# A change to a kernel

A Trainium2 kernel in Tile. Each change is traced through the code before it is run; then its result is given, and at the end why.

## The inputs

From the reference program:

~~~python
D_MODEL = 1024
BATCH = 1
SEQ = 256
DEPTH = 2
GRID_W = 64
CTX_LEN = 256
MIX = D_MODEL
D_A = MIX // 2
D_B = MIX // 2
D_C = MIX // 2
D_D = MIX // 2
CONV_A = 31
CONV_B = 4
CONV_C = 3
PAD_A = (CONV_A // 2, CONV_A // 2)
PAD_B = (2, 1)
PAD_C = (1, 1)
LRU_BLOCK = 128
N_LRU_BLOCKS = D_B // LRU_BLOCK
LRU_C = 8.0
HEAD_DIM = 64
N_HEADS_D = D_D // HEAD_DIM
WIN_H = 8
WIN_W = 16
N_EXPERTS = 16
N_GROUPS = 4
EXPERTS_PER_GROUP = N_EXPERTS // N_GROUPS
TOP_K = 2
D_FF = 512
EPS = 1e-6
N_EVEN = (DEPTH + 1) // 2
N_ODD = DEPTH // 2
kernel_name = 'hybrid_conv_lru_shortconv_natten_moe_dit'
_drawn_inputs = setup_inputs
def setup_inputs(seed: int = 0) -> dict:
    key = jax.random.key(seed)
    ks = jax.random.split(key, 32)
    D = D_MODEL
    def nrm(k, shape, s):
        return jax.random.normal(k, shape, jnp.float32) * s
    a_base = jax.random.uniform(ks[17], (N_EVEN, 2, D_B), jnp.float32, 0.9, 0.999) ** (1.0 / LRU_C)
    b_lambda = jnp.log(a_base) - jnp.log1p(-a_base)
    return {
        'x': nrm(ks[0], (BATCH, SEQ, D), 1.0),
        'c': nrm(ks[1], (BATCH, D), 1.0),
        'ctx': nrm(ks[2], (BATCH, CTX_LEN, D), 1.0),
        'c_ctx': nrm(ks[3], (D,), 1.0),
        'ada_w': nrm(ks[4], (DEPTH, D, 6 * D), 0.5 * D ** -0.5),
        'ada_b': nrm(ks[5], (DEPTH, 6 * D), 0.01),
        'norm_mix_g': 1.0 + nrm(ks[6], (DEPTH, D), 0.05),
        'norm_ffn_g': 1.0 + nrm(ks[7], (DEPTH, D), 0.05),
        'w_out': nrm(ks[8], (DEPTH, MIX, D), MIX ** -0.5),
        'ab_w_in': nrm(ks[9], (N_EVEN, D, 2 * D_A + 2 * D_B), D ** -0.5),
        'a_dw_w': nrm(ks[10], (N_EVEN, CONV_A, D_A), CONV_A ** -0.5),
        'a_dw_b': nrm(ks[11], (N_EVEN, D_A), 0.01),
        'a_ln_g': 1.0 + nrm(ks[12], (N_EVEN, D_A), 0.05),
        'a_ln_b': nrm(ks[13], (N_EVEN, D_A), 0.01),
        'b_conv_w': nrm(ks[14], (N_EVEN, CONV_B, D_B), CONV_B ** -0.5),
        'b_conv_b': nrm(ks[15], (N_EVEN, D_B), 0.01),
        'b_gate_w': nrm(ks[16], (N_EVEN, 2, 2, N_LRU_BLOCKS, LRU_BLOCK, LRU_BLOCK), LRU_BLOCK ** -0.5),
        'b_gate_b': nrm(ks[18], (N_EVEN, 2, 2, D_B), 0.01),
        'b_lambda': b_lambda,
        'cd_w_in': nrm(ks[19], (N_ODD, D, 3 * D_C + 3 * D_D), D ** -0.5),
        'c_conv_w': nrm(ks[20], (N_ODD, CONV_C, D_C), CONV_C ** -0.5),
        'd_rpb': nrm(ks[21], (N_ODD, N_HEADS_D, 2 * WIN_H - 1, 2 * WIN_W - 1), 0.1),
        'router_w': nrm(ks[22], (D, N_EXPERTS), D ** -0.5),
        'router_bias': nrm(ks[23], (N_EXPERTS,), 0.01),
        'moe_w_gate': nrm(ks[24], (DEPTH, N_EXPERTS, D, D_FF), D ** -0.5),
        'moe_w_up': nrm(ks[25], (DEPTH, N_EXPERTS, D, D_FF), D ** -0.5),
        'moe_w_down': nrm(ks[26], (DEPTH, N_EXPERTS, D_FF, D), D_FF ** -0.5),
        'final_g': 1.0 + nrm(ks[27], (D,), 0.05),
    }
def setup_inputs(seed=0):
    import zlib
    import numpy as np
    out = dict(_drawn_inputs(seed))
    spreads = {}
    factors = {'a_dw_b': 8.0, 'a_ln_g': 4.336, 'a_ln_b': 8.0, 'b_gate_b': 24.83, 'd_rpb': 34.16}
    for name, (base, spread) in spreads.items():
        noise = np.random.default_rng([zlib.crc32(name.encode()), seed]).standard_normal(out[name].shape)
        drawn = base * np.exp(spread * noise) if base else spread * noise
        out[name] = __import__('jax').numpy.asarray(drawn.astype(out[name].dtype))
    for name, factor in factors.items():
        out[name] = (out[name] * factor).astype(out[name].dtype)
    return out
~~~

## The kernel

This version passes the check below. Parts that the changes do not touch are left out, as marked.

~~~python
from collections import deque
from contextlib import ExitStack
import concourse.bass as bass
from concourse import mybir
F32 = mybir.dt.float32
F32R = mybir.dt.float32r
BF = mybir.dt.bfloat16
I32 = mybir.dt.int32
AF = mybir.ActivationFunctionType
OP = mybir.AluOpType
AX = mybir.AxisListType
D = 1024
SEQ = 256
CTX = 256
NE = 16
FF = 512
# ... lines 17 to 25 stand in the diff
        self.pool, self.c, self.live, self.high = pool, 0, 0, 0
    def _get(self, dt):
        self.c += 1
        self.live += 1
        self.high = max(self.high, self.live)
        return self.pool.tile([128, 2048], dt, name=f"s{self.c}", tag="slot", bufs=NSLOT)
    def get(self):
        return self._get(F32)
    def getr(self):
        return self._get(F32R)
    def put(self, *ts):
        self.live -= len(ts)
class Feeder:
    def __init__(self, nc, slots):
        self.nc, self.sl = nc, slots
        self.todo, self.loaded, self.ready = deque(), deque(), deque()
        self.max_raw, self.max_ready = 4, 2
    def add(self, src, inner):
        self.todo.append((src, inner))
    def load(self):
        while self.todo and len(self.loaded) < self.max_raw:
            src, inner = self.todo.popleft()
            t = self.sl.get()
            self.nc.sync.dma_start(t.rearrange("p (k f) -> p k f", f=inner), src)
            self.loaded.append(t)
    def split(self, n):
        nc = self.nc
        while len(self.ready) < n and (self.loaded or self.todo):
# ... lines 54 to 60 left out
            self.ready.append((hi, lo))
            self.load()
    def get(self):
        self.split(max(1, self.max_ready))
        return self.ready.popleft()
    def done(self, pair):
        self.sl.put(*pair)
def backbone_kernel(tc, x, c, ctx, c_ctx, ada_w, ada_b, norm_mix_g, norm_ffn_g, w_out,
                    ab_w_in, a_dw_w, a_dw_b, a_ln_g, a_ln_b, b_conv_w, b_conv_b, b_gate_w, b_gate_b, b_lambda,
                    cd_w_in, c_conv_w, d_rpb, router_w, router_bias, moe_w_gate, moe_w_up, moe_w_down, final_g,
                    out, dbg=None):
# ... lines 72 to 74 left out
        psum = es.enter_context(tc.tile_pool(name="psum", bufs=1, space=bass.MemoryType.PSUM))
        dram = es.enter_context(tc.tile_pool(name="dram", bufs=1, space=bass.MemoryType.DRAM))
        _body(tc, nc, pool, psum, dram, locals())
def _body(tc, nc, pool, psum, dram, a):
    dbg = a["dbg"] or {}
    V, S, G, T, Q = nc.vector, nc.scalar, nc.gpsimd, nc.tensor, nc.sync
    MARKS.clear()
    def mark(label, ins):
        MARKS.append((label, ins.ins.name))
# ... lines 84 to 89 stand in the diff
        return psum.tile([128, 512], F32, name="ps", tag="ps", bufs=8)
    def tmp(n=512, dt=F32):
        return pool.tile([128, 512], dt, name="tmp", tag="tmp", bufs=NTMP)[:, :n]
# ... lines 93 to 102 stand in the diff
                    compare_op=OP.not_equal, fill=1.0)
    identr = pool.tile([128, 128], F32R, name="identr")
    V.tensor_copy(identr, ident)
    onesm = pool.tile([128, 128], F32, name="onesm")
    G.memset(onesm, 1.0 / 512.0)
    half = pool.tile([128, 1], F32, name="half")
    G.memset(half, -0.5)
    def ada_unit(layer, t, k):
        s = sl.get()
        Q.dma_start(s, a["ada_w"][layer, 128 * k:128 * k + 128, 2048 * t:2048 * (t + 1)])
# ... lines 113 to 119 stand in the diff
        for r in range(2):
# ... lines 121 to 154 stand in the diff
    T.transpose(pc[:, :16], CR[:16, :128], ident[:16, :16])
    S.activation(condT[:, :, 0], pc[:, 0:8], AF.Silu)
    S.activation(condT[:, :, 1], pc[:, 8:16], AF.Silu)
    def ada_mm(pa, s, k):
        for j in range(4):
            r = T.matmul(pa[32 * j:32 * j + 32], condT[:, k], s[:, 512 * j:512 * j + 512], start=k == 0, stop=k == 7)
        sl.put(s)
        return r
    class Ada:
        def __init__(self, layer, t):
            self.layer, self.t, self.k, self.pa, self.q = layer, t, 0, None, deque()
        def load(self, n=1):
            for _ in range(n):
                k = self.k + len(self.q)
                if k < 8:
                    self.q.append(ada_unit(self.layer, self.t, k))
        def step(self, n=1):
            for _ in range(n):
                if self.k == 8:
                    return
                if not self.q:
# ... lines 176 to 183 stand in the diff
                    mark(f"ada{self.layer}{self.t}", r)
                    self.finish()
# ... lines 186 to 193 stand in the diff
                GF = tmp()
                for j in range(2):
                    for r in range(2):
# ... lines 197 to 199 left out
                    V.scalar_tensor_tensor(rows, rows, 1.0, GF[32 * j:32 * j + 2], OP.add, OP.mult)
    ss = pool.tile([128, 8], F32, name="ss")
    rs = pool.tile([128, 4], F32, name="rs")
# ... lines 203 to 226 stand in the diff
        SHs.append(SH)
# ... lines 228 to 237 stand in the diff
        nT = [sl.getr() for _ in range(4)]
        for k in range(8):
            pt = bank()
            for i in range(4):
                o = D * (i % 2) + 128 * k
                T.transpose(pt[:, 128 * i:128 * i + 128], xr[i // 2][:, o:o + 128], ident)
            t = tmp()
            for r in range(2):
                hs = slice(256 * r, 256 * r + 256)
                if r == 0:
                    V.tensor_scalar(t[:, hs], pt[:, hs], SC[:, k, r:r + 1], SH[:, k, r:r + 1], OP.mult, OP.add)
                else:
                    S.activation(t[:, hs], pt[:, hs], AF.Identity, scale=SC[:, k, r:r + 1], bias=SH[:, k, r:r + 1])
            hi, lo = xhl(nT, k)
            S.activation(hi, t, AF.Copy)
            (V if k % 2 else G).tensor_tensor(lo, t, hi.bitcast(F32), OP.subtract)
        sl.put(*xr)
        return nT
    def split_to(dst_hi, dst_lo, src, eng=G):
        S.activation(dst_hi, src, AF.Copy)
# ... lines 258 to 278 stand in the diff
    NSP8 = pool.tile([128, 8], F32, name="NSP8")
    w8 = pool.tile([128, 4, 8], F32, name="w8")
    lam = PRT[:, prow["b_lam"]:prow["b_lam"] + 8]
    S.activation(w8[:, 0], lam, AF.Abs)
    S.activation(w8[:, 0], w8[:, 0], AF.Exp, scale=-1.0)
# ... lines 284 to 297 left out
    def proj(nT, wp, col):
        whi = wp[0].rearrange("p (k f) -> p k f", f=256)
        wlo = wp[1].rearrange("p (k f) -> p k f", f=256)
        pt = bank()
        m = 0
        for k in range(8):
            xh, xl = xhl(nT, k)
            ch = whi[:, k, 128 * col:128 * col + 128]
            cl = wlo[:, k, 128 * col:128 * col + 128]
            for l, r in ((ch, xh), (ch, xl), (cl, xh)):
                ins = T.matmul(pt, l, r, start=m == 0, stop=m == 23)
                m += 1
        mark("proj", ins)
        return pt
    pend = deque(Ada(l, t) for l, t in ((0, 1), (0, 2), (1, 0), (1, 1), (1, 2)))
    def ada_fill(n):
        for _ in range(n):
            if pend:
                pend[0].step()
                if pend[0].k == 8:
                    pend.popleft()
    def seg(ap):
        return ap.rearrange("p (s t) -> p s t", s=2)
    gwt = sl.get()
    gw = gwt.rearrange("p (d g n j) -> p d g n j", d=2, g=2, n=4)
    vl = sl.get()
    for h in range(2):
        wp = feed.get()
        if h == 0:
            Q.dma_start(gw, a["b_gate_w"][0].rearrange("d g n k j -> k d g n j"))
        for col in range(2):
# ... lines 329 to 333 left out
            acc = seg(vl[:, 512 * g:512 * g + 512])
# ... lines 335 to 337 left out
                    V.tensor_scalar(acc, ub[:, :, 0:256], w, param("b_conv_b", g), OP.mult, OP.add)
# ... lines 339 to 342 left out
    def lru_gates(d):
        rg[d], iv[d], th[d] = sl.get(), sl.get(), sl.get()
        for g in range(4):
            s_ = slice(512 * g, 512 * g + 512)
            for q in range(2):
                pt = bank()
                T.matmul(pt, gw[:, d, q, g], vl[:, s_], start=True, stop=True)
                S.activation((rg, iv)[q][d][:, s_], pt, AF.Sigmoid, bias=param("b_gate_b", 8 * d + 4 * q + g))
            S.activation(th[d][:, s_], rg[d][:, s_], AF.Tanh, scale=SP8[:, 4 * d + g:4 * d + g + 1])
            V.tensor_tensor(iv[d][:, s_], iv[d][:, s_], vl[:, s_], OP.mult)
    def lru_coeff(d):
        for g in range(4):
            s_ = slice(512 * g, 512 * g + 512)
            S.activation(rg[d][:, s_], rg[d][:, s_], AF.Exp, scale=NSP8[:, 4 * d + g:4 * d + g + 1])
            a2 = tmp()
            S.activation(a2, rg[d][:, s_], AF.Square)
            V.scalar_tensor_tensor(th[d][:, s_], a2, 1.0, th[d][:, s_], OP.add, OP.mult)
    def lru_scan(d):
        for g in range(4):
            s_ = slice(512 * g, 512 * g + 512)
            S.activation(th[d][:, s_], th[d][:, s_], AF.Sqrt)
            V.tensor_tensor(iv[d][:, s_], iv[d][:, s_], th[d][:, s_], OP.mult)
            y = th[d]
            if d == 0:
                lo, hi = 512 * g, 512 * g + 256
                cs, ls = slice(hi, hi + 256), slice(lo, lo + 256)
                V.tensor_tensor_scan(y[:, cs], rg[d][:, cs], iv[d][:, cs], 0.0, OP.mult, OP.add)
                V.tensor_tensor_scan(y[:, ls], rg[d][:, ls], iv[d][:, ls], y[:, hi + 255:hi + 256], OP.mult, OP.add)
# ... lines 371 to 437 stand in the diff
        s_ = slice(512 * g, 512 * g + 512)
        V.tensor_tensor(th[1][:, s_], th[0][:, s_], th[1][:, s_], OP.add)
        ins = V.tensor_tensor(th[1][:, s_], th[1][:, s_], gg[:, s_], OP.mult)
# ... lines 441 to 446 stand in the diff
        T.matmul(pm, onesm, u2[:, 512 * g:512 * g + 512], start=g == 0, stop=g == 3)
# ... lines 448 to 461 stand in the diff
    for g in range(4):
        s_ = slice(512 * g, 512 * g + 512)
        V.tensor_tensor(u2[:, s_], u2[:, s_], sd, OP.mult)
        ins = S.activation(u2[:, s_], u2[:, s_], AF.Silu, scale=param("a_ln_g", g), bias=param("a_ln_b", g))
        split_to(mT[0][:, s_], mT[2][:, s_], u2[:, s_])
    mark("conformer", ins)
    sl.put(u2)
    dump("mT_hi0", mT[0])
    dump("mT_hi1", mT[1])
    def split_row(A, third):
        hi, lo = tmp(dt=F32R), tmp(dt=F32R)
        S.activation(hi, A[:, third - 1], AF.Copy)
        G.tensor_tensor(lo, A[:, third - 1], hi.bitcast(F32), OP.subtract)
        return hi, lo
    def row_bc(hl, j0, r, nh):
        pb = bank()
        c0 = 32 * (j0 + nh) + r
        pick = identr[:, c0:c0 + 1].broadcast_to([128, 128])
        T.matmul(pb, pick, hl[0], start=True, stop=False)
        T.matmul(pb, pick, hl[1], start=False, stop=True)
# ... lines 482 to 487 stand in the diff
            for nh in range(2):
                S.activation(gb[:, 1024 * r + 512 * nh:1024 * r + 512 * nh + 512], row_bc(hl, 0, r, nh), AF.Copy)
        for kh in khs:
            for nh in range(2):
                hi, lo = wp = feed.get()
                for i in range(ntile):
                    pt = bank()
                    m = 0
                    for k in range(4):
                        xh, xl = m_of(4 * kh + k)
                        xh, xl = xh[:, 128 * i:128 * i + 128], xl[:, 128 * i:128 * i + 128]
                        wh, wl = hi[:, 512 * k:512 * k + 512], lo[:, 512 * k:512 * k + 512]
                        for l, r_ in ((xh, wh), (xh, wl), (xl, wh)):
                            ins = T.matmul(pt, l, r_, start=m == 0, stop=m == 11)
                            m += 1
# ... lines 503 to 509 stand in the diff
        sl.put(gb)
    def add_experts(layer):
        for e in range(NE):
            units = []
            for nm in ("moe_w_gate", "moe_w_up"):
                w = a[nm][layer, e].rearrange("(p k) f -> p k f", p=128)
                units += [(w[:, k0:k0 + 4], 512) for k0 in (0, 4)]
            w = a["moe_w_down"][layer, e].rearrange("(p k) n -> p k n", p=128)
            units += [(w[:, k0:k0 + 2], 1024) for k0 in (0, 2)]
# ... lines 519 to 529 stand in the diff
    G.memset(tri, 1.0)
    G.affine_select(out=tri, in_=tri, pattern=[[1, 128]], base=0, channel_multiplier=-1, compare_op=OP.is_gt, fill=0.0)
# ... lines 532 to 535 left out
    G.affine_select(out=lowm, in_=lowm, pattern=[[1, 4], [-1, 4]], base=0, channel_multiplier=0,
                    compare_op=OP.is_gt, fill=0.0)
# ... lines 538 to 542 left out
    for i in range(4):
        G.memset(RM[:, i, :, 1], 256.0 * (i - 16))
        G.memset(RM[:, i, :, 3], 128.0 * (i - 32))
        G.tensor_copy(RM[:, i, :, 2], pcol[:, 0:1].broadcast_to([128, NE]))
# ... lines 547 to 550 left out
    S.dma_start(RB, a["router_bias"].unsqueeze(0).broadcast_to([128, NE]))
# ... lines 552 to 574 left out
    def ranks(dst, src, ng):
# ... lines 576 to 578 left out
        ot = src.unsqueeze(2).broadcast_to([128, ng, 4, 4])
# ... lines 580 to 584 left out
    def overflow(layer, nt):
        rv = nc.values_load(cnti[0:1, 0:1], min_val=0, max_val=128 * nt)
        with tc.If(rv > 128):
# ... lines 588 to 593 left out
            with tc.For_i(0, NE, 1) as e:
                for q in range(1, nt):
# ... lines 596 to 613 left out
                    for b, nm in ((0, "moe_w_gate"), (1, "moe_w_up")):
                        wsrc = a[nm][layer][bass.ds(e, 1)].rearrange("o (p k) f -> p (o k) f", p=128)
                        for h in range(2):
                            Q.dma_start(w[h].rearrange("p (k f) -> p k f", f=512), wsrc[:, 4 * h:4 * h + 4])
                        for k in range(8):
                            T.matmul(b_[b], xs[:, 128 * k:128 * k + 128], w[k // 4][:, 512 * (k % 4):512 * (k % 4) + 512],
# ... lines 620 to 622 left out
                    for k in range(4):
                        T.transpose(b_[5][:, 128 * k:128 * k + 128], hid[:, k::4], ident)
                    V.tensor_copy(xs[:, 1024:1536], b_[5])
                    wsrc = a["moe_w_down"][layer][bass.ds(e, 1)].rearrange("o (p k) n -> p (o k) n", p=128)
                    for h in range(2):
                        Q.dma_start(w[h].rearrange("p (k f) -> p k f", f=1024), wsrc[:, 2 * h:2 * h + 2])
                    for nh in range(2):
                        for k in range(4):
                            o = 1024 * (k % 2) + 512 * nh
                            T.matmul(b_[2 + nh], xs[:, 1024 + 128 * k:1152 + 128 * k], w[k // 2][:, o:o + 512],
                                     start=k == 0, stop=k == 3)
                        V.tensor_scalar(y[:, 512 * nh:512 * nh + 512], b_[2 + nh], odisp[:, 2:3], None, OP.mult)
# ... lines 635 to 641 stand in the diff
        for i in range(nt):
            rstd(i)
        for r in range(nt // 2):
            for nh in range(2):
                psc, psh = row_bc(hl2, 0, r, nh), row_bc(hl1, 2, r, nh)
                sh = tmp()
# ... lines 648 to 654 stand in the diff
        n_ = nt
        pl = bank()
        for k in range(8):
            pt = bank()
            for i in range(nt):
                o = D * (i % 2) + 128 * k
                T.transpose(pt[:, 128 * i:128 * i + 128], xn[i // 2][:, o:o + 128], ident)
            xt = tmp(128 * nt)
            (V.tensor_copy if k % 2 else S.copy)(xt, pt[:, :128 * nt])
            j = k % 4
            T.matmul(pl[32 * j:32 * j + 32, :128 * nt], RW[:, k], xt, start=k < 4, stop=k >= 4)
        lg = tmp()
        V.tensor_copy(lg[:, :128 * nt], pl[:, :128 * nt])
        sl.put(*xn)
        pl = bank()
        for i in range(nt):
            T.matmul(pl[:, 32 * i:32 * i + 32], lg[:, 128 * i:128 * i + 128], gsum, start=True, stop=True)
        ins = S.activation(score[:, :nt], pl[:, :32 * nt].rearrange("p (t e) -> p t e", t=nt)[:, :, :NE], AF.Sigmoid)
        mark("router", ins)
        dump(f"score{layer}", score)
        se, sc = selt[:, :n_], score[:, :n_]
        V.tensor_tensor(se, sc, RB.unsqueeze(1).broadcast_to([128, n_, NE]), OP.add)
# ... lines 677 to 726 left out
        def xT(e):
            s = sl.getr()
            for k4 in range(2):
                pt = bank()
                for k in range(4):
                    T.transpose(pt[:, 128 * k:128 * k + 128], xgs[:, e % 2, 4 * k4 + k::8], ident)
                S.activation(s[:, 512 * k4:512 * k4 + 512], pt, AF.Copy)
                V.tensor_tensor(s[:, 1024 + 512 * k4:1536 + 512 * k4], pt, s[:, 512 * k4:512 * k4 + 512].bitcast(F32), OP.subtract)
            return s
        def unit(out_, s, wp, k0, m, last):
            hi, lo = wp
            for k in range(4):
# ... lines 739 to 741 left out
                for l, r_ in ((xh, wh), (xh, wl), (xl, wh)):
                    ins = T.matmul(out_, l, r_, start=m == 0, stop=m == last)
                    if m == 0:
                        mark("e%d" % e, ins)
                    m += 1
            return m
        xgt, yt = sl.get(), sl.get()
        xgs, yts = xgt.rearrange("p (b d) -> p b d", b=2), yt.rearrange("p (b d) -> p b d", b=2)
        G.memset(xgt, 0.0)
        dispatch(0)
# ... lines 752 to 757 stand in the diff
                pgu.append(pb)
                m = 0
                for k0 in (0, 4):
                    wp = feed.get()
                    m = unit(pb, s, wp, k0, m, 23)
                    feed.done(wp)
            if e + 1 < NE:
                sn = xT(e + 1)
            sl_ = tmp()
            S.activation(sl_, pgu[0], AF.Silu)
            hd = tmp()
            V.tensor_tensor(hd, sl_, pgu[1], OP.mult)
            ph = bank()
            for k in range(4):
                T.transpose(ph[:, 128 * k:128 * k + 128], hd[:, k::4], ident)
            S.activation(s[:, 0:512], ph, AF.Copy)
# ... lines 774 to 777 left out
            pd0, pd1 = bank(), bank()
            for u_ in range(2):
                hi, lo = wp = feed.get()
                for k in range(2):
                    kk = 2 * u_ + k
                    xh, xl = s[:, 128 * kk:128 * kk + 128], s[:, 1024 + 128 * kk:1024 + 128 * kk + 128]
                    for l, w_ in ((xh, hi), (xh, lo), (xl, hi)):
                        for nh, pb in enumerate((pd0, pd1)):
                            T.matmul(pb, l, w_[:, 1024 * k + 512 * nh:1024 * k + 512 * nh + 512], start=m == 0, stop=m == 11)
                        m += 1
                feed.done(wp)
            y = yts[:, e % 2]
            S.activation(y[:, :512], pd0, AF.Copy, scale=disp[:, e, 2:3])
            V.tensor_scalar(y[:, 512:], pd1, disp[:, e, 2:3], None, OP.mult)
            G.indirect_dma_start(out=YD, out_offset=bass.IndirectOffsetOnAxis(ap=dispi[:, e, 0:1], axis=0),
                                 in_=y, in_offset=None, bounds_check=256 * nt - 1, oob_is_err=False)
            sl.put(s)
            if e + 1 < NE:
                s = sn
        sl.put(xgt, yt)
        if before_tail:
            before_tail()
        overflow(layer, nt)
        hl2 = split_row(A, 2)
        for r in range(nt // 2):
            gb = [row_bc(hl2, 2, r, nh) for nh in range(2)]
            for i in (2 * r, 2 * r + 1):
                ys = sl.get()
                S.dma_start(ys, YD[256 * i:256 * i + 256].rearrange("(p t) d -> p (t d)", t=2))
                V.tensor_tensor(ys[:, :D], ys[:, :D], ys[:, D:], OP.add)
# ... lines 808 to 814 stand in the diff
    Gs = []
    def gb_of(h):
# ... lines 817 to 819 left out
    def cblk(col0):
        for h in range(2):
            feed.add(cdw[:, :, col0 + 256 * h:col0 + 256 * h + 256], 256)
    def prepare_mixer1():
        cblk(2048)
        cblk(1536)
        for kh in range(2):
            feed.add(cdw[:, 4 * kh:4 * kh + 4, 2560:3072], 512)
        for col0 in (1024, 0, 512):
            cblk(col0)
# ... lines 830 to 837 stand in the diff
        S.dma_start(rp0[:NH * 15, 128:159], a["d_rpb"].rearrange("o h r c -> (o h r) c"))
        V.tensor_copy(rp0[:NH * 15, 48:79], rp0[:NH * 15, 128:159][:, ::-1])
        S.dma_start(RP, rp0[:NH * 15, :128])
        wm = rp0[:, 256:320]
        Gs.extend([sl.get(), sl.get()])
        for h in range(NH):
            for s_ in range(2):
                src = RP[15 * h + 5 - s_:15 * h + 6 - s_, 0:1]
                S.dma_start(gb_of(h)[64 * s_:64 * s_ + 64],
                            bass.AP(tensor=src.tensor, offset=src.offset, ap=[[1, 64], [128, 6], [1, 64]]))
        G.memset(wm, 0.0)
        for s_ in range(2):
            m_ = wm[64 * s_:64 * s_ + 64, ::-1]
            G.affine_select(out=m_[:, 0:48], in_=m_[:, 0:48], pattern=[[1, 48]], base=8, channel_multiplier=-1,
                            compare_op=OP.is_ge, fill=-1e30)
            G.affine_select(out=m_[:, 16:64], in_=m_[:, 16:64], pattern=[[-1, 48]], base=7 - 16, channel_multiplier=1,
                            compare_op=OP.is_ge, fill=-1e30)
# ... lines 855 to 862 stand in the diff
    for i in range(4):
        rstd(i)
    nT = norm_T(1, scaled_rows())
    def proj_lat(wp, col):
        whi = wp[0].rearrange("p (k f) -> p k f", f=256)
        wlo = wp[1].rearrange("p (k f) -> p k f", f=256)
        pt = bank()
        for k in range(8):
            o = 1024 * (k % 2)
            x2 = nT[k // 2][:, o:o + 1024].rearrange("p (a t) -> p a t", a=2)[:, :, :256]
            T.matmul(pt.rearrange("p (a t) -> p a t", a=2), whi[:, k, 128 * col:128 * col + 128], x2,
                     start=k == 0, stop=False)
            ins = T.matmul(pt[:, :256], wlo[:, k, 128 * col:128 * col + 128], x2[:, 0], start=False, stop=k == 7)
        mark("plat", ins)
        return pt
    kT, vv, pts = sl.get(), sl.get(), sl.get()
    for h in range(2):
        wp = feed.get()
        for col in range(2):
            pt = proj(nT, wp, col)
            g = 2 * h + col
            S.copy(kT[:, 512 * g:512 * g + 512], pt)
        feed.done(wp)
    qz = sl.get()
    G.memset(qz, 0.0)
    for h in range(2):
        wp = feed.get()
        for col in range(2):
# ... lines 891 to 900 left out
    for kh in range(2):
# ... lines 902 to 909 left out
        feed.done(wp)
    for i in range(4):
        (S.copy if i % 2 else V.tensor_copy)(vv[:, 512 * i:512 * i + 512], pvs[i])
    mT = [sl.getr() for _ in range(2)]
    def mhl(k):
        o = 512 * (k % 4)
        return mT[k // 4][:, o:o + 256], mT[k // 4][:, o + 256:o + 512]
    def attend(h):
        pT = pts[:, 1024 * (h % 2):1024 * (h % 2) + 1024].rearrange("p (t q) -> p t q", t=4)
        for i in range(2):
            ps = bank()
            g = h // 2
            T.matmul(ps, qz[:, 256 * h + 128 * i:256 * h + 128 * i + 128], kT[:, 512 * g:512 * g + 512], start=True, stop=True)
# ... lines 923 to 926 left out
            p_ = tmp()
            S.activation(p_, ps, AF.Exp, bias=mx[:, 0:1], accum_out=mx[:, 1:2])
            V.reciprocal(mx[:, 2:3], mx[:, 1:2])
            V.tensor_scalar(p_, p_, mx[:, 2:3], None, OP.mult)
            pt = bank()
            for kt in range(4):
# ... lines 933 to 940 stand in the diff
                h = 2 * g + hh
                T.matmul(po[64 * hh:64 * hh + 64, :256], vv[:, 512 * kt + 64 * h:512 * kt + 64 * h + 64], pTs[hh][:, kt],
                         start=kt == 0, stop=kt == 3)
        t = tmp(256)
        ins = V.tensor_copy(t, po[:, :256])
# ... lines 946 to 986 stand in the diff
    moe(1, 2)
    for i in range(2):
# ... lines 989 to 995 stand in the diff
    print("slots", sl.high)
_INS = ['x', 'c', 'ctx', 'c_ctx', 'ada_w', 'ada_b', 'norm_mix_g', 'norm_ffn_g', 'w_out', 'ab_w_in', 'a_dw_w', 'a_dw_b',
        'a_ln_g', 'a_ln_b', 'b_conv_w', 'b_conv_b', 'b_gate_w', 'b_gate_b', 'b_lambda', 'cd_w_in', 'c_conv_w', 'd_rpb',
        'router_w', 'router_bias', 'moe_w_gate', 'moe_w_up', 'moe_w_down', 'final_g']
_OUTS = [((1, 256, 1024), 'float32')]
def kernel(**inputs):
# ... lines 1002 to 1008 left out
    for name in _INS:
        v = _np.ascontiguousarray(inputs[name])
        arrays[f"in_{name}_dram"] = v
        args.append(nc.dram_tensor(f"in_{name}_dram", v.shape, _mybir.dt.from_np(v.dtype), kind="ExternalInput").ap())
    for i, (shape, dtype) in enumerate(_OUTS):
        dt = _mybir.dt.from_np(_np.dtype(dtype))
        args.append(nc.dram_tensor(f"out_{i}_dram", shape, dt, kind="ExternalOutput").ap())
# ... lines 1016 to 1019 left out
~~~

## The check

Each version is built for the chip and then run in the instruction-level simulator with its race detector on. The run must end, and the outputs must be finite and agree with the reference within bounds. A version can fail by a data race, a semaphore race, a deadlock, NaN or inf, wrong values, a read of memory that it has not written, or a refusal by the build. The simulator fills memory that was never written with NaN and refuses most reads of bytes that still belong to an earlier tile. Tile gives a tile its slot at its first write; tiles of one tag take their slots in the order in which the code first writes them, while other ready work may be reordered; a deadlock over slots is found when the kernel is built.

## Change 1, to the kernel above

~~~diff
--- before.py
+++ after.py
@@ -17,9 +17,11 @@
 EPS = 1e-6
 NH = 8
 HD = 64
-NSLOT = 19
+NSLOT = 21
 NTMP = 7
 POOL_CONV = (3,)
+ADA_V, ADA_G, ADA_E = 2, 3, 3
+RAW_M0, RAW_M1 = 8, 9
 MARKS = []
 class Slots:
     def __init__(self, pool):
@@ -84,6 +86,10 @@
     def dump(name, ap):
         if name in dbg:
             Q.dma_start(dbg[name], ap.bitcast(F32) if ap.dtype == F32R else ap)
+    def dump_h(name):
+        for r in range(2):
+            if name in dbg:
+                Q.dma_start(dbg[name][:, 2 * r:2 * r + 2], Hs[r].rearrange("p (t d) -> p t d", t=2))
     sl = Slots(pool)
     feed = Feeder(nc, sl)
     def bank():
@@ -93,10 +99,36 @@
     CR = tmp()
     S.dma_start(CR[0:8, :128], a["c"].rearrange("o (k p) -> (o k) p", p=128))
     S.dma_start(CR[8:16, :128], a["c_ctx"].rearrange("(k p) -> k p", p=128))
-    H = pool.tile([128, 4, D], F32, name="H")
-    for i in range(4):
-        src = a["x"][0] if i < 2 else a["ctx"][0]
-        Q.dma_start(H[:, i], src[128 * (i % 2):128 * (i % 2) + 128])
+    Hs = [None, None]
+    def load_h():
+        for r, nm in enumerate(("x", "ctx")):
+            Hs[r] = sl.get()
+            Q.dma_start(Hs[r].rearrange("p (t d) -> p t d", t=2), a[nm][0].rearrange("(t p) d -> p t d", p=128))
+    def Hh(i, nh):
+        o = D * (i % 2) + 512 * nh
+        return Hs[i // 2][:, o:o + 512]
+    def Hi(i):
+        return Hs[i // 2][:, D * (i % 2):D * (i % 2) + D]
+    load_h()
+    PR = tmp()
+    prow = {}
+    V.memset(PR[:, :256], 0.0)
+    n = 0
+    for name, ap in (("gmix", a["norm_mix_g"].rearrange("l (k p) -> (l k) p", p=128)),
+                     ("ada_b0", a["ada_b"][0, 0:2048].rearrange("(k p) -> k p", p=128)),
+                     ("ada_b1", a["ada_b"][1, 0:2048].rearrange("(k p) -> k p", p=128)),
+                     ("a_dw_b", a["a_dw_b"].rearrange("o (k p) -> (o k) p", p=128)),
+                     ("a_ln_g", a["a_ln_g"].rearrange("o (k p) -> (o k) p", p=128)),
+                     ("a_ln_b", a["a_ln_b"].rearrange("o (k p) -> (o k) p", p=128)),
+                     ("b_conv_w", a["b_conv_w"].rearrange("o t (k p) -> (o t k) p", p=128)),
+                     ("b_conv_b", a["b_conv_b"].rearrange("o (k p) -> (o k) p", p=128)),
+                     ("b_gate_b", a["b_gate_b"].rearrange("o d g (k p) -> (o d g k) p", p=128)),
+                     ("b_lam", a["b_lambda"].rearrange("o d (k p) -> (o d k) p", p=128))):
+        S.dma_start(PR[n:n + ap.shape[0], :128], ap)
+        prow[name] = n
+        n += ap.shape[0]
+    S.dma_start(PR[:124, 128:256], a["a_dw_w"].rearrange("o t (k p) -> (o t k) p", p=128))
+    S.dma_start(PR[:12, 256:384], a["c_conv_w"].rearrange("o t (k p) -> (o t k) p", p=128))
     ident = pool.tile([128, 128], F32, name="ident")
     G.memset(ident, 0.0)
     G.affine_select(out=ident, in_=ident, pattern=[[-1, 128]], base=0, channel_multiplier=1,
@@ -113,7 +145,6 @@
         return s
     first = [ada_unit(0, 0, k) for k in range(8)]
     Am = [pool.tile([128, 2, 512], F32, name=f"Am{l}") for l in range(2)]
-    A0 = [None, None]
     def row_params(layer):
         src = a["ada_b"][layer].rearrange("(t j n) -> j t n", t=3, j=4)
         V.memset(Am[layer], 0.0)
@@ -121,34 +152,8 @@
             for j in range(4):
                 p0 = 32 * j + r
                 S.dma_start(Am[layer][p0:p0 + 1], src[j:j + 1, 1:3])
-    def first_third(layer):
-        src = a["ada_b"][layer].rearrange("(t j n) -> j t n", t=3, j=4)
-        A0[layer] = tmp()
-        V.memset(A0[layer], 0.0)
-        for r in range(2):
-            for j in range(4):
-                p0 = 32 * j + r
-                S.dma_start(A0[layer][p0:p0 + 1], src[j:j + 1, 0])
-    first_third(0)
     row_params(0)
     row_params(1)
-    PR = tmp()
-    prow = {}
-    V.memset(PR[:, :128], 0.0)
-    n = 0
-    for name, ap in (("gmix", a["norm_mix_g"].rearrange("l (k p) -> (l k) p", p=128)),
-                     ("a_dw_b", a["a_dw_b"].rearrange("o (k p) -> (o k) p", p=128)),
-                     ("a_ln_g", a["a_ln_g"].rearrange("o (k p) -> (o k) p", p=128)),
-                     ("a_ln_b", a["a_ln_b"].rearrange("o (k p) -> (o k) p", p=128)),
-                     ("b_conv_w", a["b_conv_w"].rearrange("o t (k p) -> (o t k) p", p=128)),
-                     ("b_conv_b", a["b_conv_b"].rearrange("o (k p) -> (o k) p", p=128)),
-                     ("b_gate_b", a["b_gate_b"].rearrange("o d g (k p) -> (o d g k) p", p=128)),
-                     ("b_lam", a["b_lambda"].rearrange("o d (k p) -> (o d k) p", p=128)),
-                     ("c_conv_w", a["c_conv_w"].rearrange("o t (k p) -> (o t k) p", p=128))):
-        S.dma_start(PR[n:n + ap.shape[0], :128], ap)
-        prow[name] = n
-        n += ap.shape[0]
-    S.dma_start(PR[:124, 128:256], a["a_dw_w"].rearrange("o t (k p) -> (o t k) p", p=128))
     condT = pool.tile([128, 8, 32], F32, name="condT")
     V.memset(condT, 0.0)
     pc = bank()
@@ -176,8 +181,6 @@
                     self.load()
                 if self.pa is None:
                     self.pa = bank()
-                    if A0[self.layer] is None:
-                        first_third(self.layer)
                 r = ada_mm(self.pa, self.q.popleft(), self.k)
                 self.k += 1
                 if self.k == 8:
@@ -186,8 +189,7 @@
         def finish(self):
             l, t = self.layer, self.t
             if t == 0:
-                V.tensor_tensor(A0[l], self.pa, A0[l], OP.add)
-                channel_vectors(l)
+                channel_vectors(l, self.pa)
             else:
                 V.tensor_tensor(Am[l][:, t - 1], self.pa, Am[l][:, t - 1], OP.add)
             if t == 2:
@@ -203,24 +205,28 @@
     def rstd(i):
         sq = tmp()
         for nh in range(2):
-            S.activation(sq, H[:, i, 512 * nh:512 * nh + 512], AF.Square, accum_out=ss[:, 2 * i + nh:2 * i + nh + 1])
+            S.activation(sq, Hh(i, nh), AF.Square, accum_out=ss[:, 2 * i + nh:2 * i + nh + 1])
         G.tensor_tensor(rs[:, i:i + 1], ss[:, 2 * i:2 * i + 1], ss[:, 2 * i + 1:2 * i + 2], OP.add)
         G.tensor_scalar(rs[:, i:i + 1], rs[:, i:i + 1], 1.0 / D, EPS, OP.mult, OP.add)
         G.tensor_tensor(rs[:, i:i + 1], rs[:, i:i + 1], half, OP.pow)
     PRT = pool.tile([128, 128], F32, name="PRT")
-    DWT = pool.tile([128, 124], F32, name="DWT")
+    DWT = pool.tile([128, 140], F32, name="DWT")
     def param(name, i=0):
         return PRT[:, prow[name] + i:prow[name] + i + 1]
     SCs, SHs = [], []
-    def channel_vectors(layer):
+    def channel_vectors(layer, pa):
         SC = pool.tile([128, 8, 2], F32, name=f"SC{layer}")
         SH = pool.tile([128, 8, 2], F32, name=f"SH{layer}")
+        A0 = tmp()
+        V.tensor_copy(A0, pa)
         pt = bank()
         for kk in range(4):
-            T.transpose(pt[:, 128 * kk:128 * kk + 128], A0[layer][:, 128 * kk:128 * kk + 128], ident)
+            T.transpose(pt[:, 128 * kk:128 * kk + 128], A0[:, 128 * kk:128 * kk + 128], ident)
         v = pt.rearrange("p (kk j r) -> p kk j r", kk=4, j=4)
         for j in range(4):
-            V.tensor_copy((SH if j < 2 else SC)[:, 4 * (j % 2):4 * (j % 2) + 4], v[:, :, j, 0:2])
+            bo = prow[f"ada_b{layer}"] + 4 * j
+            b = PRT[:, bo:bo + 4].unsqueeze(2).broadcast_to([128, 4, 2])
+            V.tensor_tensor((SH if j < 2 else SC)[:, 4 * (j % 2):4 * (j % 2) + 4], v[:, :, j, 0:2], b, OP.add)
         g = PRT[:, prow["gmix"] + 8 * layer:prow["gmix"] + 8 * layer + 8].unsqueeze(2).broadcast_to([128, 8, 2])
         V.scalar_tensor_tensor(SC, SC, 1.0, g, OP.add, OP.mult)
         SCs.append(SC)
@@ -228,10 +234,10 @@
     def xhl(nT, k):
         o = 1024 * (k % 2)
         return nT[k // 2][:, o:o + 512], nT[k // 2][:, o + 512:o + 1024]
-    def scaled_rows():
-        xr = [sl.get(), sl.get()]
+    def scaled_rows(in_place=False):
+        xr = Hs if in_place else [sl.get(), sl.get()]
         for i in range(4):
-            V.tensor_scalar(xr[i // 2][:, D * (i % 2):D * (i % 2) + D], H[:, i], rs[:, i:i + 1], None, OP.mult)
+            V.tensor_scalar(xr[i // 2][:, D * (i % 2):D * (i % 2) + D], Hi(i), rs[:, i:i + 1], None, OP.mult)
         return xr
     def norm_T(layer, xr):
         SC, SH = SCs[layer], SHs[layer]
@@ -258,21 +264,26 @@
         eng.tensor_tensor(dst_lo, src, dst_hi.bitcast(F32), OP.subtract)
     for i in range(4):
         rstd(i)
-    xr = scaled_rows()
+    xr = scaled_rows(True)
     pp = bank()
     T.transpose(pp[:, :128], PR[:, :128], ident)
     T.transpose(pp[:, 128:252], PR[:124, 128:256], ident[:124, :124])
+    T.transpose(pp[:, 256:268], PR[:12, 256:384], ident[:12, :12])
     V.tensor_copy(PRT, pp[:, :128])
-    V.tensor_copy(DWT, pp[:, 128:252])
+    V.tensor_copy(DWT, pp[:, 128:268])
     ada00 = Ada(0, 0)
     ada00.q.extend(first)
     ada00.step(8)
     nT = norm_T(0, xr)
+    Hs[:] = [None, None]
     abw = a["ab_w_in"][0].rearrange("(k p) n -> p k n", p=128)
-    for b in (2, 1, 0, 3):
+    for b in (2, 0, 1, 3):
         for h in range(2):
             feed.add(abw[:, :, 512 * b + 256 * h:512 * b + 256 * h + 256], 256)
     w0 = a["w_out"][0].rearrange("(k p) n -> p k n", p=128)
+    for kh in (1, 0):
+        for nh in range(2):
+            feed.add(w0[:, 4 * kh:4 * kh + 4, 512 * nh:512 * nh + 512], 512)
     feed.max_raw = 2
     feed.load()
     SP8 = pool.tile([128, 8], F32, name="SP8")
@@ -371,67 +382,63 @@
             else:
                 V.tensor_tensor_scan(y[:, s_][:, ::-1], rg[d][:, s_][:, ::-1], iv[d][:, s_][:, ::-1], 0.0, OP.mult, OP.add)
         sl.put(rg[d], iv[d])
-    sg = sl.get()
+    lru_gates(0)
+    lru_coeff(0)
+    lru_scan(0)
+    pv = []
+    for h in range(2):
+        wp = feed.get()
+        for col in range(2):
+            pv.append(proj(nT, wp, col))
+            ada_fill(ADA_V)
+        feed.done(wp)
+    ups = [sl.get(), sl.get()]
+    for s_ in ups:
+        G.memset(s_[:, :1152], 0.0)
+    ups_ = [ups[g // 2][:, 576 * (g % 2):576 * (g % 2) + 572].rearrange("p (s t) -> p s t", s=2) for g in range(4)]
     for h in range(2):
         wp = feed.get()
         for col in range(2):
             pt = proj(nT, wp, col)
             g = 2 * h + col
-            S.activation(sg[:, 512 * g:512 * g + 512], pt, AF.Sigmoid)
+            sg = tmp()
+            S.activation(sg, pt, AF.Sigmoid)
+            V.tensor_tensor(ups_[g][:, :, 15:271], seg(pv[g]), seg(sg), OP.mult)
+            ada_fill(ADA_G)
         feed.done(wp)
-        ada_fill(2)
-    lru_gates(0)
-    u2 = sl.get()
-    for h in range(2):
-        wp = feed.get()
-        ups = sl.get()
-        G.memset(ups[:, :1152], 0.0)
-        for col in range(2):
-            pt = proj(nT, wp, col)
-            g = 2 * h + col
-            up = ups[:, 576 * col:576 * col + 572].rearrange("p (s t) -> p s t", s=2)
-            V.tensor_tensor(up[:, :, 15:271], seg(pt), seg(sg[:, 512 * g:512 * g + 512]), OP.mult)
-            dst = seg(u2[:, 512 * g:512 * g + 512])
-            if g in POOL_CONV:
-                for t in range(31):
-                    w = DWT[:, 4 * t + g:4 * t + g + 1]
-                    if t == 0:
-                        S.activation(dst, up[:, :, 0:256], AF.Identity, scale=w, bias=param("a_dw_b", g))
-                    else:
-                        m_ = tmp()
-                        S.activation(seg(m_), up[:, :, t:t + 256], AF.Copy, scale=w)
-                        ins = G.tensor_tensor(dst, dst, seg(m_), OP.add)
-            else:
-                for t in range(31):
-                    w = DWT[:, 4 * t + g:4 * t + g + 1]
-                    if t == 0:
-                        V.tensor_scalar(dst, up[:, :, 0:256], w, param("a_dw_b", g), OP.mult, OP.add)
-                    else:
-                        ins = V.scalar_tensor_tensor(dst, up[:, :, t:t + 256], w, dst, OP.mult, OP.add)
-            mark(f"conv{g}", ins)
-        sl.put(ups)
-        feed.done(wp)
-        ada_fill(2)
-    sl.put(sg)
-    lru_coeff(0)
-    lru_scan(0)
-    lru_gates(1)
-    lru_coeff(1)
-    lru_scan(1)
-    sl.put(gwt, vl)
     gg = sl.get()
-    for kh in (1, 0):
-        for nh in range(2):
-            feed.add(w0[:, 4 * kh:4 * kh + 4, 512 * nh:512 * nh + 512], 512)
     for h in range(2):
         wp = feed.get()
         for col in range(2):
             pt = proj(nT, wp, col)
             g = 2 * h + col
             S.activation(gg[:, 512 * g:512 * g + 512], pt, AF.Gelu_apprx_tanh)
+            ada_fill(ADA_E)
         feed.done(wp)
-        ada_fill(2)
     sl.put(*nT)
+    u2 = sl.get()
+    def conv31(g):
+        dst = seg(u2[:, 512 * g:512 * g + 512])
+        up = ups_[g]
+        for t in range(31):
+            w = DWT[:, 4 * t + g:4 * t + g + 1]
+            src = up[:, :, t:t + 256]
+            if g in POOL_CONV:
+                if t == 0:
+                    ins = S.activation(dst, src, AF.Identity, scale=w, bias=param("a_dw_b", g))
+                else:
+                    m_ = tmp()
+                    S.activation(seg(m_), src, AF.Copy, scale=w)
+                    ins = G.tensor_tensor(dst, dst, seg(m_), OP.add)
+            elif t == 0:
+                ins = V.tensor_scalar(dst, src, w, param("a_dw_b", g), OP.mult, OP.add)
+            else:
+                ins = V.scalar_tensor_tensor(dst, src, w, dst, OP.mult, OP.add)
+        mark(f"conv{g}", ins)
+    lru_gates(1)
+    lru_coeff(1)
+    lru_scan(1)
+    sl.put(gwt, vl)
     mT = [None] * 4
     mT[1], mT[3] = sl.getr(), sl.getr()
     for g in range(4):
@@ -441,6 +448,10 @@
         split_to(mT[1][:, s_], mT[3][:, s_], th[1][:, s_])
     mark("lru", ins)
     sl.put(gg, *th)
+    for g in (3, 0, 1, 2):
+        conv31(g)
+        ada_fill(6)
+    sl.put(*ups)
     ada_fill(40)
     pm = bank()
     for g in range(4):
@@ -448,14 +459,14 @@
     for g in range(4):
         s_ = slice(512 * g, 512 * g + 512)
         V.tensor_tensor(u2[:, s_], u2[:, s_], pm, OP.subtract)
-    pv = bank()
+    pvar = bank()
     for g in range(4):
         s_ = slice(512 * g, 512 * g + 512)
         sq = tmp()
         S.activation(sq, u2[:, s_], AF.Square)
-        T.matmul(pv, onesm, sq, start=g == 0, stop=g == 3)
+        T.matmul(pvar, onesm, sq, start=g == 0, stop=g == 3)
     sd = tmp()
-    V.tensor_scalar(sd, pv, EPS, None, OP.add)
+    V.tensor_scalar(sd, pvar, EPS, None, OP.add)
     S.activation(sd, sd, AF.Sqrt)
     V.reciprocal(sd, sd)
     mT[0], mT[2] = sl.getr(), sl.getr()
@@ -482,6 +493,8 @@
         return pb
     def out_proj(A, m_of, ntile, khs):
         gb = sl.get()
+        if Hs[0] is None:
+            load_h()
         nr = (ntile + 1) // 2
         hl = split_row(A, 1)
         for r in range(nr):
@@ -503,7 +516,7 @@
                     t = tmp()
                     go = 1024 * (i // 2) + 512 * nh
                     V.tensor_tensor(t, pt, gb[:, go:go + 512], OP.mult)
-                    hs = H[:, i, 512 * nh:512 * nh + 512]
+                    hs = Hh(i, nh)
                     V.tensor_tensor(hs, hs, t, OP.add)
                 feed.done(wp)
             mark(f"wout{kh}", ins)
@@ -519,11 +532,11 @@
             for u in units:
                 feed.add(*u)
     add_experts(0)
-    feed.max_raw = 4
+    feed.max_raw = RAW_M0
     out_proj(Am[0], lambda k: (mT[k // 4][:, 512 * (k % 4):512 * (k % 4) + 512],
                                mT[2 + k // 4][:, 512 * (k % 4):512 * (k % 4) + 512]), 4, (1, 0))
     sl.put(*mT)
-    dump("H", H)
+    dump_h("H")
     iota = pool.tile([128, 128], F32, name="iota")
     G.iota(iota, pattern=[[1, 128]], base=0, channel_multiplier=0, allow_small_or_imprecise_dtypes=True)
     tri = pool.tile([128, 128], BF, name="tri")
@@ -635,7 +648,7 @@
                     G.indirect_dma_start(out=YD, out_offset=bass.IndirectOffsetOnAxis(ap=odispi[:, 0:1], axis=0),
                                          in_=y, in_offset=None, bounds_check=256 * nt - 1, oob_is_err=False)
             sl.put(xs, ys, xgt, *w)
-    def moe(layer, nt, before_tail=None):
+    def moe(layer, nt, before_tail=None, midway=None):
         A = Am[layer]
         hl1, hl2 = split_row(A, 1), split_row(A, 2)
         xn = [sl.get() for _ in range(nt // 2)]
@@ -648,7 +661,7 @@
                 S.activation(sh, psh, AF.Copy)
                 for i in (2 * r, 2 * r + 1):
                     x_ = xn[r][:, D * (i % 2) + 512 * nh:D * (i % 2) + 512 * nh + 512]
-                    V.scalar_tensor_tensor(x_, H[:, i, 512 * nh:512 * nh + 512], rs[:, i:i + 1], psc, OP.mult, OP.mult)
+                    V.scalar_tensor_tensor(x_, Hh(i, nh), rs[:, i:i + 1], psc, OP.mult, OP.mult)
                     (G if i % 2 else V).tensor_tensor(x_, x_, sh, OP.add)
             for i in (2 * r, 2 * r + 1):
                 S.dma_start(XN[128 * i:128 * i + 128], xn[r][:, D * (i % 2):D * (i % 2) + D])
@@ -752,6 +765,8 @@
         dispatch(1)
         s = xT(0)
         for e in range(NE):
+            if e == 8 and midway:
+                midway()
             pgu = []
             for _ in range(2):
                 pb = bank()
@@ -808,7 +823,7 @@
                 for nh in range(2):
                     yh = ys[:, 512 * nh:512 * nh + 512]
                     V.tensor_tensor(yh, yh, gb[nh], OP.mult)
-                    hs = H[:, i, 512 * nh:512 * nh + 512]
+                    hs = Hh(i, nh)
                     ins = V.tensor_tensor(hs, hs, yh, OP.add)
                 sl.put(ys)
         mark("moe", ins)
@@ -830,8 +845,9 @@
         for kh in (1, 0):
             for nh in range(2):
                 feed.add(w1[:, 4 * kh:4 * kh + 4, 512 * nh:512 * nh + 512], 512)
-        feed.max_raw = 4
+        feed.max_raw = 3
         feed.load()
+    def position_bias():
         RP = dram.tile([NH * 15, 128], F32, name="RP")
         rp0 = tmp()
         V.memset(rp0[:NH * 15, :128], 0.0)
@@ -855,8 +871,8 @@
         for h in range(NH):
             G.tensor_tensor(gb_of(h), gb_of(h), wm.unsqueeze(1).broadcast_to([128, 6, 64]), OP.add)
     feed.max_ready = 3
-    moe(0, 4, prepare_mixer1)
-    dump("H0", H)
+    moe(0, 4, prepare_mixer1, position_bias)
+    dump_h("H0")
     if dbg.get("stop") == 1:
         return
     feed.max_ready = 2
@@ -933,8 +949,37 @@
                 T.transpose(pt[:, 128 * kt:128 * kt + 128], p_[:, 128 * kt:128 * kt + 128], ident)
             S.copy(pT[:, :, 128 * i:128 * i + 128], pt.rearrange("p (t q) -> p t q", t=4))
         return pT
+    cgs = sl.get()
+    cpad = [cgs[:, 258 * g:258 * g + 258] for g in range(4)]
+    G.memset(cgs, 0.0)
+    def conv_unit(u):
+        part, h = u // 2, u % 2
+        wp = feed.get()
+        for col in range(2):
+            pt = proj_lat(wp, col)
+            g = 2 * h + col
+            t = tmp(256)
+            S.copy(t, pt[:, 256:])
+            if part == 0:
+                V.tensor_tensor(cpad[g][:, 1:257], pt[:, :256], t, OP.add)
+                continue
+            V.tensor_tensor(t, pt[:, :256], t, OP.add)
+            if part == 1:
+                V.tensor_tensor(cpad[g][:, 1:257], cpad[g][:, 1:257], t, OP.mult)
+            else:
+                acc = tmp(256)
+                for q in range(3):
+                    w = DWT[:, 128 + 4 * q + g:129 + 4 * q + g]
+                    if q == 0:
+                        V.tensor_scalar(acc, cpad[g][:, 0:256], w, None, OP.mult)
+                    else:
+                        V.scalar_tensor_tensor(acc, cpad[g][:, q:q + 256], w, acc, OP.mult, OP.add)
+                V.tensor_tensor(acc, acc, t, OP.mult)
+                split_to(*mhl(g), acc)
+        feed.done(wp)
     for g in range(4):
         pTs = [attend(2 * g), attend(2 * g + 1)]
+        conv_unit(g)
         po = bank()
         for kt in range(4):
             for hh in range(2):
@@ -946,41 +991,16 @@
         split_to(*mhl(4 + g), t)
     mark("attn", ins)
     sl.put(pts, kT, qz, vv, *Gs)
-    cgs = sl.get()
-    cpad = [cgs[:, 258 * g:258 * g + 258] for g in range(4)]
-    G.memset(cgs, 0.0)
-    for part in range(3):
-        for h in range(2):
-            wp = feed.get()
-            for col in range(2):
-                pt = proj_lat(wp, col)
-                g = 2 * h + col
-                t = tmp(256)
-                S.copy(t, pt[:, 256:])
-                if part == 0:
-                    V.tensor_tensor(cpad[g][:, 1:257], pt[:, :256], t, OP.add)
-                    continue
-                V.tensor_tensor(t, pt[:, :256], t, OP.add)
-                if part == 1:
-                    V.tensor_tensor(cpad[g][:, 1:257], cpad[g][:, 1:257], t, OP.mult)
-                else:
-                    acc = tmp(256)
-                    for q in range(3):
-                        w = param("c_conv_w", 4 * q + g)
-                        if q == 0:
-                            V.tensor_scalar(acc, cpad[g][:, 0:256], w, None, OP.mult)
-                        else:
-                            V.scalar_tensor_tensor(acc, cpad[g][:, q:q + 256], w, acc, OP.mult, OP.add)
-                    V.tensor_tensor(acc, acc, t, OP.mult)
-                    split_to(*mhl(g), acc)
-            feed.done(wp)
+    for u in (4, 5):
+        conv_unit(u)
     sl.put(cgs, *nT)
     dump("m1_0", mT[0])
     dump("m1_1", mT[1])
     add_experts(1)
+    feed.max_raw = RAW_M1
     out_proj(Am[1], mhl, 2, (1, 0))
     sl.put(*mT)
-    dump("H1m", H)
+    dump_h("H1m")
     fg = sl.get()
     S.dma_start(fg[:, :D], a["final_g"].unsqueeze(0).broadcast_to([128, D]))
     feed.max_ready = 3
@@ -989,7 +1009,7 @@
         rstd(i)
         o_ = fg if i == 1 else None
         ot = sl.get()
-        V.scalar_tensor_tensor(ot[:, :D], H[:, i], rs[:, i:i + 1], fg[:, :D], OP.mult, OP.mult)
+        V.scalar_tensor_tensor(ot[:, :D], Hi(i), rs[:, i:i + 1], fg[:, :D], OP.mult, OP.mult)
         Q.dma_start(a["out"][0, 128 * i:128 * i + 128], ot[:, :D])
         sl.put(ot)
     sl.put(fg)
~~~

### Trace

1. Hunks in order.
- `NSLOT` 19→21; new `ADA_*`, `RAW_M0, RAW_M1 = 8, 9`; `dump_h` (debug).
- `H` becomes two "slot" tiles `Hs`. `PR` (tag "tmp") moves up, with memset `:256`, new `ada_b0/1` rows, and `c_conv_w` in `PR[:12, 256:384]`.
- `A0`/`first_third` removed; `channel_vectors` takes `pa` and adds the bias from `PRT`.
- `DWT` 124→140 columns.
- `scaled_rows(True)` works in place; a third transpose goes into `pp[:, 256:268]`; the copy reads `pp[:, 128:268]`; feed order `(2, 0, 1, 3)`, `w0` queued early.
- Mixer 0 reordered: four `pv` banks held, two `ups` slots, `conv31` later, `pvar` renamed.
- `out_proj` reloads `Hs`; `moe` gets `midway`; `position_bias` runs at expert 8.
- `conv_unit` is interleaved with `attend` and takes weights from `DWT[:, 128+...]`.

2. SBUF. Two more slots add 16 KiB per partition, and `H` (4×1024×4 B = 16 KiB) leaves. `DWT` grows 64 B. The full total needs pools that are left out.

3. `PR` rows: 16+16+16+4+4+4+16+4+16+8 = 104 ≤ 128. The memset covers rows 104 to 127 of `:128`. The third transpose reads `PR[:12, 256:384]`, exactly what its DMA writes: 3 taps × 4 = 12 rows.

4. Writers of `pp`, by column: `pp[:, :128]`, `pp[:, 128:252]`, `pp[:, 256:268]`. The new reader is `V.tensor_copy(DWT, pp[:, 128:268])`. Does every column read have a writer under the name `pp`? Columns 128 to 251 and 256 to 267 do. Columns 252 to 255 (bytes 1008 to 1023 of the bank, all 128 partitions) have none. The widened `V.memset(PR[:, :256], 0.0)` zeroes SBUF only; the second transpose still takes 124 rows and emits 124 columns. `pp` is the second `bank()` in code order, after `pc`, whose printed writer is `pc[:, :16]`. In a fresh bank or in the bank of `pc`, those four columns were not written by `pp`. The Trainium skill, page "PSUM — Partial Sum Buffer", states that a first matmul clears only status bits and that bytes it does not write keep their old data, so the transposes fill nothing in the gap. The earlier copy read `128:252` only. The copy therefore reads unwritten PSUM on every schedule.

5. Where the gap lands: `DWT[:, 124:128]`. `conv31` reads column `4*t+g`, at most 4·30+3 = 123. `conv_unit` reads `128+4*q+g`, 128 to 139, which is `pp` 256 to 267, row `4q+g` of `c_conv_w`. No printed line consumes 124 to 127, so the fill would not reach the output; the fault is the read itself.

6. Bias in `channel_vectors`. `ada_mm` writes all four 32-partition blocks of `pa`, so `V.tensor_copy(A0, pa)` reads written data. `v[p, kk, j, r]` is channel 512j+128kk+p. The bias column is `prow+4*j+kk`, channel 128(4j+kk)+p: j=0, kk=0 gives p; j=3, kk=3 gives 1920+p. They agree. One tensor input is PSUM, the other SBUF. `PRT` is written before `ada00.step(8)`.

7. In-place rows. `rstd` reads `Hh` first; the scaling writes the same range it reads, and Tile tracks that order on the tile. `norm_T` returns the two slots, `Hs[:] = [None, None]` follows, and `load_h()` in the first `out_proj` restores x and ctx before `hs` is updated. The rearrange `(t p) d -> p t d` puts row block t at offset 1024·t, as `Hi(i)` expects. The second `scaled_rows()` takes new slots.

8. Feed order. Block 2 feeds the LRU, block 0 gives `pv`, block 1 the sigmoid, block 3 the gelu, then four `w0` units. Before the change block 1 was the gate and block 0 the value, so the roles hold. `ups_[g]` lies at 0 or 576, two segments of 286; the write is 15:271 and tap 30 reads 30:286, inside the memset `:1152`. `seg(pv[g])` is the single PSUM input.

9. PSUM banks in mixer 0, even if all were held at once: four `pv`, one `pa`, one `pt`, one more inside `channel_vectors`: 7 of 8. Each `pv[g]` is freed by its multiply, which needs one further bank only.

10. Slots in mixer 0. Worst printed point, gelu phase: `nT` 4, raw 2, pairs 4, `gwt`/`vl` 2, `th[0]` 1, `ups` 2, `gg` 1, ada unit 1 = 17. First `out_proj`: `mT` 4, `gb` 1, `Hs` 2, raw 8, pairs 4 = 19. Both fit 21. The body of `split` is left out; two tiles per pair are counted.

11. Slots in `moe(0)` after expert 8: `Hs` 2, `Gs` 2, `xgt`/`yt` 2, `s`/`sn` 2, raw 8, three pairs 6 = 22 against 21. Is that a cycle? The 22nd tile belongs to the third pair, split ahead of use. The down matmuls of `u_ = 0` need the oldest ready pair, `s`, and `pd0`/`pd1`, none of them a new slot tile. That ready work may be reordered ahead, it releases two slots, and the late pair is then written. The excess costs a stall. Lines 677 to 726 are left out and are not counted.

12. Slots in mixer 1: `Hs[0]` 1 (`Hs[1]` has its last printed read in `scaled_rows()`), `Gs` 2, `nT` 4, `kT`/`vv`/`pts`/`qz` 4, `mT` 2, `cgs` 1, raw 3, pairs 4 = 21. `moe(1)`: 1 + `fg` 1 + raw 9 + 6 + 2 + 2 = 21. Both are at the limit and within it.

13. `conv_unit` 0 to 5 take the units of `cblk` 1024, 0, 512 as parts 0, 0, 1, 1, 2, 2, the order of the removed loop. `cpad` ends at 1032, under `G.memset(cgs, 0.0)`. Units 4 and 5 write `mhl(0..3)`; attention writes `mhl(4..7)`. `position_bias` holds `rp0` as one of seven "tmp" slots while the expert loop takes `sl_` and `hd`, and `Gs` is filled long before `attend`.

14. Weighing. The slot excess of step 11 would be met at build time, but it opens through the ready pair and is only a possible fault. The read of `pp[:, 252:256]` in step 4 is certain, happens in the opening section, and matches the listed failure of reading memory the version has not written. A pass remains possible only if the NaN fill is carried silently into the four unused `DWT` columns. The forecast is a failure at `V.tensor_copy(DWT, pp[:, 128:268])` for a read of unwritten PSUM.

Verdict before the run: it reads memory that it has not written, or goes out of bounds (chance of passing: 27 in 100).

### Result

The version read memory that it had not written, or went out of bounds.

~~~text
RuntimeError: Attempt to read data for psum tensor ps_169 (id: 2) accessed memory that's partially uninitialized
~~~

## Trying a fix

Step 4 found this fault. The message's partially uninitialized read of PSUM tensor ps_169 fits `pp`, whose columns 252 to 255 no transpose writes. The name's number itself cannot be recounted. The repair tried here copies only the written columns, keeping the taps' offset 128 in `DWT`.

~~~diff
--- before.py
+++ after.py
@@ -271,5 +271,6 @@
     T.transpose(pp[:, 256:268], PR[:12, 256:384], ident[:12, :12])
     V.tensor_copy(PRT, pp[:, :128])
-    V.tensor_copy(DWT, pp[:, 128:268])
+    V.tensor_copy(DWT[:, :124], pp[:, 128:252])
+    V.tensor_copy(DWT[:, 128:140], pp[:, 256:268])
     ada00 = Ada(0, 0)
     ada00.q.extend(first)
~~~

The two copies read 124 and 12 columns, each written by its own transpose. `DWT[:, 124:128]` stays unwritten, but the printed readers take columns up to 123 and 128 to 139. No tile, slot or bank is added. The failing version was built before it read PSUM, so slots and space already fit. What remains is a race or wrong value in the reordered mixers, which the early stop hid; the traced indices speak against it. Chance of passing: 88 in 100.

The patched version passed the check.

The run confirms that the two narrower copies remove the refused read and that the check met no second fault behind it; the patched version was not run on a chip. The patch cures the fault: the four unwritten columns are no longer read, and no part of the change is given up. It costs one more Vector copy, and `DWT[:, 124:128]` stays unwritten and unread. The layout of `pp` is another place to mend.

## Why change 1 failed

The deciding rule comes from the message: a range that a Vector copy reads must be written in full. Zeroing the source in SBUF does not fill PSUM columns that no transpose writes. The kernel before the change was protected because its copy, `pp[:, 128:252]`, stopped exactly where its writer stopped.

Only the checker objects, as far as the printed code goes (not run on a chip): the old bytes would land in `DWT` columns that no printed line reads.

The trace in hindsight. Step 4 decided it, by listing the writers of `pp` column by column against the widened copy. The result settles the doubt in step 14: the read is refused, and the fill is not carried silently into unused `DWT` columns. The patched version keeps `NSLOT = 21` and `RAW_M0` at 8, so the 22 tiles counted in step 11 caused no deadlock at the build. Steps 10 to 12 rested on the left-out body of `split`, with two tiles per pair assumed. The stall in step 11 was a guess about the schedule, which the pass neither shows nor excludes. Step 2 could not form the SBUF total; the build accepted it.

To carry over. When several transposes are packed into one PSUM bank and one copy is widened to cover them, list each writer's column range and check that the ranges meet with no gap. A piece narrower than 128 followed by a piece placed at a round offset beyond its end leaves one.
